# A change to a kernel

A Trainium2 kernel in Tile. Each change is traced through the code before it is run; then its result is given, and at the end why.

## The inputs

From the reference program:

~~~python
D_MODEL = 1024
BATCH = 1
SEQ = 256
DEPTH = 2
HEAD_DIM = 64
A_HEADS = 6
A_WIDTH = A_HEADS * HEAD_DIM
B_Q_HEADS = 6
B_KV_HEADS = 2
B_WIDTH = B_Q_HEADS * HEAD_DIM
B_KV_WIDTH = B_KV_HEADS * HEAD_DIM
C_HEADS = 4
C_WIDTH = C_HEADS * HEAD_DIM
D_MIX = A_WIDTH + B_WIDTH + C_WIDTH
IN_SPLITS = (3 * A_WIDTH, A_WIDTH, 2 * A_HEADS, 2 * A_HEADS,
             B_WIDTH, B_KV_WIDTH, B_KV_WIDTH,
             2 * C_WIDTH, C_WIDTH, C_WIDTH, C_WIDTH)
D_IN = sum(IN_SPLITS)
CONV_K = 5
GDN_CHUNK = 64
HGRN_CHUNK = 64
Q_BLOCK = 128
GRID_W = 64
ROPE_AXIS_DIM = HEAD_DIM // 2
ROPE_THETA = 10000.0
MEM_TOKENS = 256
X_HEADS = 4
X_HEAD_DIM = D_MODEL // X_HEADS
D_FF = 2816
N_EXPERTS = 8
TOP_K = 2
D_FF_EXPERT = 3584
MOE_BLOCK = 128
N_DENSE = (DEPTH + 1) // 2
N_MOE = DEPTH // 2
DN_ALPHA = (2 * DEPTH) ** 0.25
DN_BETA = (8 * DEPTH) ** -0.25
LN_EPS = 1e-5
RMS_EPS = 1e-6
kernel_name = 'hybrid_parallel_heads_deepnorm_encoder'
~~~

The reference program's inputs, by name, type and shape:

~~~text
x: float32 [1, 256, 1024]
mem: float32 [1, 256, 1024]
w_in: float32 [2, 1024, 3480]
conv_w: float32 [2, 5, 1152]
gdn_a_log: float32 [2, 2, 6]
gdn_dt_bias: float32 [2, 2, 6]
gdn_norm_w: float32 [2, 64]
q_norm_w: float32 [2, 64]
k_norm_w: float32 [2, 64]
hgrn_lb_logits: float32 [2, 256]
hgrn_norm_w: float32 [2, 64]
w_out: float32 [2, 1024, 1024]
ln1_g: float32 [2, 1024]
ln1_b: float32 [2, 1024]
xq: float32 [2, 1024, 1024]
xk: float32 [2, 1024, 1024]
xv: float32 [2, 1024, 1024]
xo: float32 [2, 1024, 1024]
ln2_g: float32 [2, 1024]
ln2_b: float32 [2, 1024]
ffn_wg: float32 [1, 1024, 2816]
ffn_wu: float32 [1, 1024, 2816]
ffn_wd: float32 [1, 2816, 1024]
moe_router: float32 [1, 1024, 8]
moe_wg: float32 [1, 8, 1024, 3584]
moe_wu: float32 [1, 8, 1024, 3584]
moe_wd: float32 [1, 8, 3584, 1024]
ln3_g: float32 [2, 1024]
ln3_b: float32 [2, 1024]
~~~

## The kernel

This version passes the check below. Parts that the changes do not touch are left out, as marked.

~~~python
import math
from contextlib import ExitStack, contextmanager
import numpy as np
import concourse.bass as bass
import concourse.tile as tile
from concourse import mybir
from concourse._compat import with_exitstack
F32 = mybir.dt.float32
F32R = mybir.dt.float32r
I32 = mybir.dt.int32
U32 = mybir.dt.uint32
AF = mybir.ActivationFunctionType
OP = mybir.AluOpType
AX = mybir.AxisListType
PSUM = bass.MemoryType.PSUM
P = 128
D = 1024
KT = D // P
S = 256
NH = S // P
L = 2
HD = 64
AH, AW = 6, 384
CH, CW = 4, 256
D_IN = 3480
D_FF = 2816
NE = 8
FE = 3584
XH = 4
ALPHA = (2 * L) ** 0.25
LN_EPS = 1e-5
RMS_EPS = 1e-6
NRAW = 5
LEVELS = (16, 8, 4, 2, 1)
def _constants():
# ... lines 36 to 39 left out
    parts = {}
# ... lines 41 to 47 left out
    parts["iotas"] = np.concatenate([np.tile(p[None, :], (P, 1)), np.tile(NE - np.arange(NE)[None, :], (P, 1))], 1)
# ... lines 49 to 52 left out
    hm, pm = [], []
# ... lines 54 to 75 left out
    ang = np.stack([(tok // 64).astype(np.float32)[:, None] * inv,
                    (tok % 64).astype(np.float32)[:, None] * inv], 1).astype(np.float64)
    cos, sin = np.cos(ang), np.sin(ang)
    ct = np.stack([cos, cos], 2).reshape(NH, P, 64).transpose(1, 0, 2)
    st = np.stack([-sin, sin], 2).reshape(NH, P, 64).transpose(1, 0, 2)
    parts["cos"], parts["sin"] = ct, st
    cols, where = [], {}
    at = 0
    for k, v in parts.items():
        v = np.asarray(v, np.float32).reshape(P, -1)
        where[k] = (at, v.shape[1])
        at += v.shape[1]
        cols.append(v)
    return np.concatenate(cols, 1), where
def _vec(a, n, **k):
    return a
@with_exitstack
def tile_encoder(ctx: ExitStack, tc: tile.TileContext, a: dict, out: bass.AP, cw: dict, dbg=None, stop=None):
    nc = tc.nc
    V, A, G, T, SY = nc.vector, nc.scalar, nc.gpsimd, nc.tensor, nc.sync
    R_ = lambda ap: ap.bitcast(F32)
    def D_(name, ap):
        if dbg is not None and name in dbg:
            SY.dma_start(dbg[name], ap)
    con = ctx.enter_context(tc.tile_pool(name="con", bufs=1))
    act = ctx.enter_context(tc.tile_pool(name="act", bufs=1))
    psa = ctx.enter_context(tc.tile_pool(name="psa", bufs=4, space=PSUM))
    psb = ctx.enter_context(tc.tile_pool(name="psb", bufs=4, space=PSUM))
    A.preload_act_table_set("natural_log_exp_and_others")
    def bank(pool, tag, name, dt=F32):
        return pool.tile([P, 512], dt, name=name, tag=tag)
    def small(name, shape):
        n, w = cw[name]
        t = con.tile([P, w], F32, name="c_" + name)
        A.dma_start(t, a["consts"][:, n:n + w])
        return t
    ident = small("ident", None)
    strict = small("strict", None).rearrange("p (d j) -> p d j", d=2)
    incl = small("incl", None).rearrange("p (d j) -> p d j", d=2)
    tri = small("tri", None).rearrange("p (d j) -> p d j", d=2)
    blk64 = small("blk64", None)
    before = small("before", None)
    iotas = small("iotas", None)
    i32 = small("i32", None)
    sl32 = small("sl32", None).rearrange("p (d j) -> p d j", d=2)
    pm = small("pm", None).rearrange("p (l j) -> p l j", l=6)
    cost = small("cos", None).rearrange("p (h j) -> p h j", h=2)
    sint = small("sin", None).rearrange("p (h j) -> p h j", h=2)
    n0, w0 = cw["hm"]
    n1, w1 = cw["strict32"]
    hm = con.tile([P, w0 + w1], F32R, name="hm")
    with tc.tile_pool(name="tmp0", bufs=1) as tmp0:
        hmr = tmp0.tile([P, w0 + w1], F32, name="hmr")
        A.dma_start(hmr, a["consts"][:, n0:n0 + w0 + w1])
        V.tensor_copy(hm, hmr)
    strict32 = hm[:, w0:].rearrange("p (d j) -> p d j", d=2)
    hm = hm[:, :w0].rearrange("p (d l j) -> p d l j", d=2, l=6)
    ones = con.tile([P, P], F32, name="ones")
    G.memset(ones, 1.0)
    kc = con.tile([P, 4], F32, name="kc")
# ... lines 136 to 138 left out
    G.memset(kc[:, 3:4], LN_EPS)
    eps_b, l8_b, z_b, lne_b = (kc[:, i:i + 1] for i in range(4))
    rows = con.tile([P, L, 280], F32, name="rows")
    A.dma_start(rows, a["rows"][None].to_broadcast([P, L, 280]))
    cwt = con.tile([P, L, 9, 5], F32, name="cwt")
    A.dma_start(cwt, a["conv"].rearrange("l p f k -> p l f k"))
    rth = con.tile([P, KT, NE], F32R, name="rth")
    rtl = con.tile([P, KT, NE], F32R, name="rtl")
    nega = con.tile([P, L, 12], F32, name="nega")
    lb = con.tile([P, 2, CW], F32, name="lb")
    A.activation(nega, rows[:, :, 0:12], AF.Exp)
    V.tensor_scalar(nega, nega, -1.0, None, op0=OP.mult)
    with tc.tile_pool(name="tmp1", bufs=1) as tmp1:
        rt = tmp1.tile([P, KT, NE], F32, name="rt")
        A.dma_start(rt, a["moe_router"][0].rearrange("(k p) e -> p k e", p=P))
        V.tensor_copy(rth, rt)
        V.tensor_sub(rtl, rt, R_(rth))
        lbt = tmp1.tile([P, 2, CW], F32, name="lbt")
        A.dma_start(lbt, a["lbl"][None].to_broadcast([P, 2, CW]))
        V.tensor_max(lb[:, 0], lbt[:, 0], lbt[:, 1])
        V.tensor_sub(lbt[:, 0], lbt[:, 0], lb[:, 0])
        V.tensor_sub(lbt[:, 1], lbt[:, 1], lb[:, 0])
        A.activation(lbt, lbt, AF.Exp)
        V.tensor_add(lb[:, 0], lbt[:, 0], lbt[:, 1])
        V.reciprocal(lb[:, 1], lb[:, 0])
        V.tensor_mul(lb[:, 0], lbt[:, 1], lb[:, 1])
        V.tensor_scalar(lb[:, 1], lb[:, 0], -1.0, 1.0, op0=OP.mult, op1=OP.add)
    x = act.tile([P, NH, D], F32, name="x")
    A.dma_start(x, a["x"].rearrange("(h p) d -> p h d", p=P))
    def opT(name):
        return (act.tile([P, KT, S], F32R, name=name + "h", tag="opTh"),
                act.tile([P, KT, S], F32R, name=name + "l", tag="opTl"))
    wst = ctx.enter_context(ExitStack())
    rawp = [wst.enter_context(tc.tile_pool(name="WR", bufs=2))]
    split = [None]
    ln_end = []
    @contextmanager
    def weights(name, bufs=2, side="left"):
        if split[0] is not None:
            yield
            return
        with tc.tile_pool(name="W" + name, bufs=bufs, side=side, reuse_waits="tile") as pool:
            split[0] = pool
            yield
            split[0] = None
    def wload(src, n0, n1, late=()):
        n = n0 * n1
        W = split[0]
        raw = rawp[0].tile([P, 2048], F32, name="wr")
        SY.dma_start(raw[:, :n].rearrange("p (a b) -> p a b", a=n0), src)
        h = W.tile([P, 2048], F32R, name="wh")
        l = W.tile([P, 2048], F32R, name="wl")
        c = n // 2
        with ExitStack() as es:
            for i in late:
                es.enter_context(tc.issue_after(i.ins))
            for s in (slice(0, c), slice(c, n)):
                A.activation(h[:, s], raw[:, s], AF.Copy)
                V.tensor_sub(l[:, s], raw[:, s], R_(h[:, s]))
        v = lambda t: t[:, :n].rearrange("p (a b) -> p a b", a=n0)
        return v(h), v(l)
    def run(steps):
        for _ in steps:
            pass
    def together(*parts):
        done = [0.0] * len(parts)
        live = list(range(len(parts)))
        while live:
            i = min(live, key=lambda i: done[i])
            try:
                done[i] = next(parts[i])
            except StopIteration:
                live.remove(i)
    def proj_feat(*args):
        run(proj_feat_steps(*args))
    def proj_tok(*args):
        run(proj_tok_steps(*args))
    def proj_feat_steps(src, c0, ncol, xh, xl, evac):
        wv = src.rearrange("(k p) n -> p k n", p=P)
        for c in range(0, ncol, 256):
            w = min(256, ncol - c)
            wh, wl = wload(wv[:, :, c0 + c:c0 + c + w], KT, w)
            for f in range(w // P):
                ps = bank(psb, "pb", "ps_f")
                fs = slice(f * P, (f + 1) * P)
                for k in range(KT):
                    T.matmul(ps[:, :S], wh[:, k, fs], xh[:, k, :], start=k == 0, stop=False)
                    T.matmul(ps[:, :S], wh[:, k, fs], xl[:, k, :], start=False, stop=False)
                    T.matmul(ps[:, :S], wl[:, k, fs], xh[:, k, :], start=False, stop=k == KT - 1)
                    yield
                evac(c // P + f, ps[:, :S])
    def proj_tok_steps(src, c0, w, xh, xl, evac):
        wv = src.rearrange("(k p) n -> p k n", p=P)
        pss = [bank(psb, "pb", "ps_t") for _ in range(NH)]
# ... lines 233 to 242 left out
        for hf in range(NH):
            evac(hf, pss[hf][:, :w])
    def evac_split(h, l, ps):
        return A.activation(h, ps, AF.Copy), V.tensor_sub(l, ps, R_(h))
    def rms_rstd(dst, ss, n, bias=None):
        A.activation(dst, ss, AF.Ln, bias=eps_b, scale=1.0 / n)
        A.activation(dst, dst, AF.Exp, scale=-0.5, bias=z_b if bias is None else bias)
    def slots(pool, tag, size, bufs):
        def g(name, dims, dt=F32):
            n = math.prod(dims)
            assert n <= size
            t = pool.tile([P, size], dt, name=name, tag=tag, bufs=bufs)[:, :n]
            if len(dims) == 1:
                return t
            names = [f"d{i}" for i in range(len(dims))]
            return t.rearrange(f"p ({' '.join(names)}) -> p {' '.join(names)}",
                               **{k: v for k, v in zip(names[1:], dims[1:])})
        return g
    def log_sig(dst, src):
        A.activation(dst, src, AF.Exp, scale=-1.0)
        A.activation(dst, dst, AF.Ln, bias=1.0)
    def sigm(dst, src):
        log_sig(dst, src)
        A.activation(dst, dst, AF.Exp, scale=-1.0)
    def mixer(l, xh, xl, kctx, xctx):
        wi = a["w_in"][l]
        with tc.tile_pool(name=f"mx{l}", bufs=1) as M, ExitStack() as mctx:
            M1 = mctx.enter_context(tc.tile_pool(name=f"mw{l}", bufs=1))
            g2 = slots(M, "g2", 512, 4)
            g_ = slots(M, "a15", AW, 22)
            wctx = ExitStack()
            wctx.enter_context(weights(f"m{l}", side="right"))
            cpad = M1.tile([P, 9, S + 4], F32, name="cpad", tag="big")
            G.memset(cpad[:, :, 0:2], 0.0)
            G.memset(cpad[:, :, S + 2:S + 4], 0.0)
            qs = M.tile([P, 9, S], F32, name="qs")
            def ev_conv(f, ps):
                A.activation(cpad[:, f, 2:S + 2], ps, AF.Copy)
                cv = cwt[:, l, f]
                V.tensor_scalar(qs[:, f], cpad[:, f, 0:S], cv[:, 0:1], None, op0=OP.mult)
                for t in range(1, 5):
                    V.scalar_tensor_tensor(qs[:, f], cpad[:, f, t:t + S], cv[:, t:t + 1], qs[:, f],
                                           op0=OP.mult, op1=OP.add)
                sgm = g2("sgm", (S,))
                sigm(sgm, qs[:, f])
                V.tensor_mul(qs[:, f], qs[:, f], sgm)
            def A1():
                beta = M.tile([P, NH, 12], F32, name="beta")
                ld = M.tile([P, NH, 12], F32, name="ld")
                dt = M.tile([P, 3, NH, 12], F32, name="dt")
# ... lines 293 to 323 left out
                ef = M.tile([P, NH, 2, 12], F32, name="ef")
                cdp = M.tile([P, 4, 2, 3], F32, name="cdp")
                ldm = M.tile([P, NH, 2, 12], F32, name="ldm")
# ... lines 327 to 344 left out
                fb = M.tile([P, NH, 12], F32, name="fb")
# ... lines 346 to 379 left out
                small_t = lambda nm, bufs: M1.tile([P, AH, 32], F32, name=nm, bufs=bufs)
                pview = lambda nm: bank(psa, "pa", nm)[:, :192].rearrange("p (h i) -> p h i", h=AH)
                U, Tt = {}, {}
                rb = M1.tile([P, 32, 32], F32, name="rb")
                rt = M1.tile([P, 32, 32], F32, name="rt32")
                wm = M1.tile([P, 32, 32], F32, name="wm")
                tm = M1.tile([P, 256], F32, name="tm32")
# ... lines 387 to 407 left out
                wb = M1.tile([P, 32, 32], F32, name="rb")
# ... lines 409 to 415 left out
                for ch in chains:
# ... lines 417 to 423 left out
                    Y = small_t("Y", 4)
# ... lines 425 to 436 left out
            def A2(k_t, v_t, beta, ef, cdp, fb, AT, U64, col_b):
                n_mm = [0]
                def mm(*args, **kw):
                    n_mm[0] += 1
                    T.matmul(*args, **kw)
# ... lines 442 to 473 left out
                for step in range(4):
                    for d in range(2):
# ... lines 476 to 495 left out
                        s_new = M.tile([P, 3, 64], F32, name="sa", bufs=6)
# ... lines 497 to 502 left out
                for hf in range(NH):
# ... lines 504 to 538 left out
                    for f in range(3):
                        T.transpose(ps[:, f * P:(f + 1) * P], oa[:, 2 * f:2 * f + 2].rearrange("p h d -> p (h d)"), ident)
                    o = (slice(None), slice(0, 3), slice(hf * P, hf * P + P))
                    evac_split(mh[o], ml[o], ps[:, :AW].rearrange("p (f t) -> p f t", f=3))
            proj_feat(wi, 0, 3 * AW, xh, xl, ev_conv)
            zs = [g_("zs", (AH, HD)) for _ in range(NH)]
            bd = M.tile([P, NH, 24], F32, name="bd")
            def ev_z(hf, ps):
                V.tensor_copy(bd[:, hf], ps[:, AW:AW + 24])
                z = ps[:, :AW].rearrange("p (h d) -> p h d", h=AH)
                sigm(zs[hf], z)
                V.tensor_mul(zs[hf], zs[hf], z)
            proj_tok(wi, 3 * AW, AW + 24, xh, xl, ev_z)
            a1 = A1()
            c2 = slots(M1, "c2", 512, 6)
            qc = c2("qc", (2, S))
            def ev_q(f, ps):
                sgm = g2("sgm", (S,))
                sigm(sgm, ps)
                V.scalar_tensor_tensor(qc[:, f], sgm, 0.125, ps, op0=OP.mult, op1=OP.mult)
            sg = [c2("sg", (2, CW)) for _ in range(NH)]
            ci = c2("ci", (NH, CW))
            vb = M1.tile([P, NH, 2, HD], F32, name="vb")
            cg = c2("cg", (NH, CW))
            def ev_c0(hf, ps):
                V.tensor_copy(vb[:, hf].rearrange("p h d -> p (h d)"), ps[:, 0:128])
                log_sig(sg[hf][:, 0], ps[:, 128:384])
            def ev_c1(hf, ps):
                log_sig(sg[hf][:, 1], ps[:, 0:256])
                V.tensor_copy(ci[:, hf], ps[:, 256:512])
            proj_tok(wi, 2072, 384, xh, xl, ev_c0)
            proj_tok(wi, 2456, 512, xh, xl, ev_c1)
            proj_feat(wi, 2968, CW, xh, xl, ev_q)
            proj_tok(wi, 3224, 256, xh, xl, lambda hf, ps: sigm(cg[:, hf], ps))
            qk = [M1.tile([P, 8, HD], F32, name="qk", bufs=2) for _ in range(NH)]
            proj_tok(wi, 1560, 512, xh, xl,
                     lambda hf, ps: A.activation(qk[hf], ps.rearrange("p (h d) -> p h d", h=8), AF.Copy))
            wctx.close()
            M2 = mctx.enter_context(tc.tile_pool(name=f"my{l}", bufs=1))
            mh, ml = opT("mix")
            mixer_c(l, M, M1, M2, sg, qc, ci, cg, mh, ml)
            mixer_b(l, M, M2, g2, qk, vb, mh, ml)
            mctx.close()
            kv = kctx.enter_context(tc.tile_pool(name=f"kv{l}", bufs=1, side="right", reuse_waits="tile"))
            kx = kv.tile([P, KT, S], F32, name="kx")
            vx = kv.tile([P, NH, D], F32, name="vx")
            xctx.enter_context(weights(f"k{l}", side="right"))
            with tc.tile_pool(name=f"me{l}", bufs=1, side="right", reuse_waits="tile") as ME:
                together(A2(*a1), memory_kv(l, ME, kx, vx))
        return mh, ml, kx, vx
    def memory_kv(l, ME, kx, vx):
        memh = ME.tile([P, KT, S], F32R, name="memh")
        meml = ME.tile([P, KT, S], F32R, name="meml")
        mr = rawp[0].tile([P, 2048], F32, name="wr").rearrange("p (k t) -> p k t", k=KT)
        SY.dma_start(mr, a["memT"].rearrange("(k p) t -> p k t", p=P))
        for k0 in (0, 4):
            evac_split(memh[:, k0:k0 + 4], meml[:, k0:k0 + 4], mr[:, k0:k0 + 4])
        n = 0
        for _ in proj_feat_steps(a["xk"][l], 0, D, memh, meml, lambda f, ps: A.activation(kx[:, f], ps, AF.Copy)):
            n += 1
            yield n / 128
        for c in range(2):
            for _ in proj_tok_steps(a["xv"][l], c * 512, 512, memh, meml,
                                    lambda hf, ps: A.activation(vx[:, hf, c * 512:c * 512 + 512], ps, AF.Copy)):
                n += 2
                yield n / 128
    def head_norm(M, o, nh, gate, tag):
        sq = M.tile([P, nh, HD], F32, name="sq" + tag, bufs=1)
        A.activation(sq, o, AF.Square)
        ss = M.tile([P, 2, nh], F32, name="ss" + tag, bufs=2)
        V.tensor_reduce(ss[:, 0], sq, axis=AX.X, op=OP.add)
        rms_rstd(ss[:, 1], ss[:, 0], HD)
        V.tensor_mul(o, o, ss[:, 1, :, None].to_broadcast([P, nh, HD]))
        V.tensor_mul(o, o, gate)
    def softmax_rows(M, ps, n, scale, pt):
        st = M.tile([P, 3, n], F32, name="sm", bufs=3)
        V.tensor_reduce(st[:, 0], ps, axis=AX.X, op=OP.max)
        V.tensor_scalar(st[:, 0], st[:, 0], -scale, None, op0=OP.mult)
        for i in range(n):
            A.activation(pt[:, i], ps[:, i], AF.Exp, scale=scale, bias=st[:, 0, i:i + 1], accum_out=st[:, 1, i:i + 1])
        V.reciprocal(st[:, 2], st[:, 1])
        for i in range(n):
            V.tensor_scalar(pt[:, i], pt[:, i], st[:, 2, i:i + 1], None, op0=OP.mult)
    def mixer_b(l, M, M2, g_, qk, vb, mh, ml):
        qkT = [M2.tile([P, 2, S], F32, name="qkT", bufs=2) for _ in range(2)]
        for hf in range(NH):
            q = qk[hf]
            rt = g_("rt", (8, HD))
            A.activation(rt, q, AF.Square)
            ss = M.tile([P, 2, 8], F32, name="ssb", bufs=2)
            V.tensor_reduce(ss[:, 0], rt, axis=AX.X, op=OP.add)
            rms_rstd(ss[:, 1], ss[:, 0], HD)
            V.tensor_mul(q, q, ss[:, 1, :, None].to_broadcast([P, 8, HD]))
            G.tensor_mul(q[:, 0:6], q[:, 0:6], rows[:, l, None, 88:152].to_broadcast([P, 6, HD]))
            G.tensor_mul(q[:, 6:8], q[:, 6:8], rows[:, l, None, 152:216].to_broadcast([P, 2, HD]))
            sw = g_("sw", (8, 2, 2, 16))
            qv = q.rearrange("p h (a b f) -> p h a b f", a=2, b=2)
            sv = sint[:, hf].rearrange("p (a b f) -> p a b f", a=2, b=2)
            for a_ in range(2):
                for b in range(2):
                    V.tensor_mul(sw[:, :, a_, b], qv[:, :, a_, 1 - b], sv[:, a_, b, None, :].to_broadcast([P, 8, 16]))
            V.tensor_mul(q, q, cost[:, hf, None, :].to_broadcast([P, 8, HD]))
            swf = sw.rearrange("p h a b f -> p h (a b f)")
            ro = rt[:, 0:6].rearrange("p (t e) d -> p t e d", e=2)
            for e in range(2):
                V.tensor_add(ro[:, :, e], q[:, 3 * e:3 * e + 3], swf[:, 3 * e:3 * e + 3])
            V.tensor_add(rt[:, 6:8], q[:, 6:8], swf[:, 6:8])
            ps = bank(psb, "pb", "ps_qT").rearrange("p (f t) -> p f t", f=4)
            for f in range(4):
                T.transpose(ps[:, f], rt[:, 2 * f:2 * f + 2].rearrange("p h d -> p (h d)"), ident)
            for i in range(2):
                A.activation(qkT[i][:, :, hf * P:hf * P + P], ps[:, 2 * i:2 * i + 2], AF.Copy)
        for t in range(3):
            for e in range(2):
                h = e * 3 + t
                r = slice(e * 64, e * 64 + 64)
                PT = g_("PT", (2, S))
                ps = bank(psb, "pb", "ps_sc").rearrange("p (h k) -> p h k", h=2)
                for hf in range(NH):
                    T.matmul(ps[:, hf], qkT[t // 2][r, t % 2, hf * P:hf * P + P], qkT[1][r, 1, :], start=True, stop=True)
                pt = g_("pt", (2, S))
                softmax_rows(M, ps, 2, 0.125, pt)
                pp = bank(psb, "pb", "ps_PT").rearrange("p (k q) -> p k q", k=2)
                for hf in range(NH):
                    for k in range(2):
                        T.transpose(pp[:, k, hf * P:hf * P + P], pt[:, hf, k * P:k * P + P], ident)
                A.activation(PT, pp, AF.Copy)
                po = bank(psb, "pb", "ps_ob")
                oe = slice((h % 2) * 64, (h % 2) * 64 + 64)
                for k in range(2):
                    T.matmul(po[oe, :S], vb[:, k, e, :], PT[:, k, :], start=k == 0, stop=k == 1)
                evac_split(mh[oe, 3 + h // 2, :], ml[oe, 3 + h // 2, :], po[oe, :S])
    def mixer_c(l, MS, MX, M, sg, qc, ci, cg, mh, ml):
        g_ = slots(M, "c", 512, 11)
        kf, lfh, lfl = [], [], []
        for hf in range(NH):
            sl = g_("sl", (2, CW))
            A.activation(sl, sg[hf], AF.Exp, scale=-1.0)
            if l > 0:
                V.tensor_mul(sl, sl, lb[:, 1, None, :].to_broadcast([P, 2, CW]))
                V.tensor_add(sl, sl, lb[:, 0, None, :].to_broadcast([P, 2, CW]))
                A.activation(sg[hf], sl, AF.Ln)
            else:
# ... lines 682 to 684 left out
            lfh.append(M.tile([P, 2, CW], F32R, name="lfh", bufs=2))
            lfl.append(M.tile([P, 2, CW], F32R, name="lfl", bufs=2))
# ... lines 687 to 690 left out
        for hf in range(NH):
# ... lines 692 to 697 left out
        ks = g_("ks", (2, S))
        V.tensor_add(ks, kT[0], kT[1])
        qd = [g_("qd", (2, S)) for _ in range(2)]
        cd = [M.tile([P, 2, 8], F32, name="cd", bufs=2) for _ in range(2)]
        pa = g_("pa", (NH, CH, 32))
        for hf in range(NH):
            tok = slice(hf * P, hf * P + P)
            X = MX.tile([P, 2, 6, 2, P], F32, name="X", tag="big")
            for d in range(2):
                for hp in range(2):
                    for l0 in (0, 3):
                        ps = bank(psb, "pb", "ps_X")[:, :AW]
                        rhs = hm[:, d, l0:l0 + 3].rearrange("p l t -> p (l t)")
                        fs = slice(hp * P, hp * P + P)
                        T.matmul(ps, lfh[hf][:, d, fs], rhs, start=True, stop=False)
                        T.matmul(ps, lfl[hf][:, d, fs], rhs, start=False, stop=True)
                        A.activation(X[:, d, l0:l0 + 3, hp], ps.rearrange("p (l t) -> p l t", l=3), AF.Exp)
            kx, qx = (rawp[0].tile([P, 2048], F32, name="wr")[:, :1280].rearrange("p (l h t) -> p l h t", l=5, h=2)
                      for _ in range(2))
            for li, h in enumerate(LEVELS):
                bv = lambda t: t.rearrange("p h (b two t) -> p h b two t", two=2, t=h)
                for d in range(2):
                    V.tensor_mul(bv(kx[:, li])[:, :, :, d], bv(X[:, d, li])[:, :, :, d], bv(kT[d][:, :, tok])[:, :, :, d])
                    G.tensor_mul(bv(qx[:, li])[:, :, :, 1 - d], bv(X[:, d, li])[:, :, :, 1 - d],
                                 bv(qc[:, :, tok])[:, :, :, 1 - d])
            for d in range(2):
# ... lines 724 to 742 left out
        SA = {}
# ... lines 744 to 769 left out
        for hf in range(NH):
# ... lines 771 to 797 left out
    def gains(l, i, pool, tag):
        lp = pool.tile([P, 2, D], F32, name=tag)
        A.dma_start(lp, a["lnp"][l, 2 * i:2 * i + 2][None].to_broadcast([P, 2, D]))
        return lp
    def resid_ln(l, i, pool, srcs, final=None, rows_ready=None, lp=None):
        lp = lp or gains(l, i, pool, "lp")
        st = act.tile([P, NH, 2, 6], F32, name="bst", bufs=2)
        mv = act.tile([P, NH, 4], F32, name="mv", bufs=2)
        def add(hf, c, ps, first=True):
            xs = x[:, hf, c * 512:c * 512 + 512]
            if first:
                V.scalar_tensor_tensor(xs, xs, ALPHA, ps, op0=OP.mult, op1=OP.add)
            else:
                V.tensor_add(xs, xs, ps)
        th, tl = opT("xT") if final is None else (None, None)
        def norm(hf):
            for c in range(2):
                V.bn_stats(st[:, hf, c], x[:, hf, c * 512:c * 512 + 512])
            V.bn_aggr(mv[:, hf, 0:2], st[:, hf])
            A.activation(mv[:, hf, 2:3], mv[:, hf, 1:2], AF.Ln, bias=lne_b)
            A.activation(mv[:, hf, 2:3], mv[:, hf, 2:3], AF.Exp, scale=-0.5, bias=z_b)
            for c in range(2):
                cs = slice(c * 512, c * 512 + 512)
                V.scalar_tensor_tensor(x[:, hf, cs], x[:, hf, cs], mv[:, hf, 0:1], lp[:, 0, cs], op0=OP.subtract, op1=OP.mult)
                V.scalar_tensor_tensor(x[:, hf, cs], x[:, hf, cs], mv[:, hf, 2:3], lp[:, 1, cs], op0=OP.mult, op1=OP.add)
                if final is not None:
                    final(hf, c)
                    continue
                ps = bank(psb, "pb", "ps_xT").rearrange("p (k t) -> p k t", k=4)
                for k in range(4):
                    T.transpose(ps[:, k, :], x[:, hf, (4 * c + k) * P:(4 * c + k + 1) * P], ident)
                o = (slice(None), slice(4 * c, 4 * c + 4), slice(hf * P, (hf + 1) * P))
                ln_end[:] = evac_split(th[o], tl[o], ps)
        srcs(add, norm)
        if rows_ready is not None:
            for hf in range(NH):
                rows_ready(hf)
        return th, tl
    def tok_out(w, xh, xl):
        def srcs(add, norm):
            proj_tok(w, 0, 512, xh, xl, lambda hf, ps: add(hf, 0, ps))
            wv = w.rearrange("(k p) n -> p k n", p=P)
            ws = [wload(wv[:, kh * 4:kh * 4 + 4, 512:1024], 4, 512) for kh in range(2)]
            for hf in range(NH):
                ps = bank(psb, "pb", "ps_t")
                ts = slice(hf * P, (hf + 1) * P)
                for k in range(KT):
                    wh, wl = ws[k // 4]
                    T.matmul(ps, xh[:, k, ts], wh[:, k % 4], start=k == 0, stop=False)
                    T.matmul(ps, xh[:, k, ts], wl[:, k % 4], start=False, stop=False)
                    T.matmul(ps, xl[:, k, ts], wh[:, k % 4], start=False, stop=k == KT - 1)
                add(hf, 1, ps)
            for hf in range(NH):
                norm(hf)
        return srcs
    def cross(l, mh, ml, kx, vx, rows_pool=None):
        with tc.tile_pool(name=f"cx{l}", bufs=1, reuse_waits="tile") as C, weights(f"c{l}", 4):
            qx = C.tile([P, KT, S], F32, name="qx", tag="qx")
            xh, xl = resid_ln(l, 0, C, tok_out(a["w_out"][l], mh, ml))
            oh, ol = opT("ox")
            def probs(h):
                ps = bank(psa, "pa", "ps_xs").rearrange("p (q k) -> p q k", q=2)
                for hf in range(NH):
                    for k in range(2):
                        T.matmul(ps[:, hf], qx[:, 2 * h + k, hf * P:hf * P + P], kx[:, 2 * h + k, :],
                                 start=k == 0, stop=k == 1)
                pt = C.tile([P, NH, S], F32, name="pt", tag="pt", bufs=2)
                softmax_rows(C, ps, NH, 1.0 / 16, pt)
                return pt
            def values(h, pt):
                pp = bank(psa, "pa", "ps_xp").rearrange("p (k q) -> p k q", k=2)
                for hf in range(NH):
                    for k in range(2):
                        T.transpose(pp[:, k, hf * P:hf * P + P], pt[:, hf, k * P:k * P + P], ident)
                PT = C.tile([P, 2, S], F32, name="PT", bufs=2)
                A.activation(PT, pp, AF.Copy)
                po = bank(psa, "pa", "ps_xo").rearrange("p (f q) -> p f q", f=2)
                for f in range(2):
                    fs = slice((2 * h + f) * P, (2 * h + f + 1) * P)
                    for k in range(2):
                        T.matmul(po[:, f], vx[:, k, fs], PT[:, k, :], start=k == 0, stop=k == 1)
                evac_split(oh[:, 2 * h:2 * h + 2], ol[:, 2 * h:2 * h + 2], po)
            pt = None
            for h in range(XH):
                proj_feat(a["xq"][l], h * 256, 256, xh, xl,
                          lambda f, ps: A.activation(qx[:, 2 * h + f], ps, AF.Copy))
                if h:
                    values(h - 1, pt)
                pt = probs(h)
            values(XH - 1, pt)
            if l < L - 1:
                return resid_ln(l, 1, C, tok_out(a["xo"][l], oh, ol))
            tok = [rows_pool.tile([P, NH, D], F32R, name=n) for n in ("xtokh", "xtokl")]
            def ready(hf):
                A.activation(tok[0][:, hf], x[:, hf], AF.Copy)
                V.tensor_sub(tok[1][:, hf], x[:, hf], R_(tok[0][:, hf]))
                G.tensor_scalar(x[:, hf], x[:, hf], ALPHA, None, op0=OP.mult)
            return resid_ln(l, 1, C, tok_out(a["xo"][l], oh, ol), rows_ready=ready), tok
    def ffn(l, i, xh, xl):
        with tc.tile_pool(name=f"ff{l}", bufs=1) as FP, weights(f"f{l}", 4):
            wg = a["ffn_wg"][i].rearrange("(k p) n -> p k n", p=P)
            wu = a["ffn_wu"][i].rearrange("(k p) n -> p k n", p=P)
            wd = a["ffn_wd"][i].rearrange("(k p) n -> p k n", p=P)
            nch = D_FF // 256
            def srcs(add, norm):
# ... lines 903 to 921 left out
                for c in range(nch):
                    hh = FP.tile([P, 2, S], F32R, name="hh", bufs=3)
                    hl = FP.tile([P, 2, S], F32R, name="hl", bufs=3)
                    gs = FP.tile([P, 2, S], F32, name="gs", bufs=2)
# ... lines 926 to 943 left out
                down(*prev)
            return resid_ln(l, 2, FP, srcs)
    def moe(l, i, xh, xl, xth, xtl):
        wgs, wus, wds = a["moe_wg"][i], a["moe_wu"][i], a["moe_wd"][i]
        with tc.tile_pool(name="mo", bufs=1) as O:
            pr = bank(psb, "pb", "ps_rt")
            for k in range(KT):
                T.matmul(pr[0:NE, :S], rth[:, k], xh[:, k], start=k == 0, stop=False)
                T.matmul(pr[0:NE, :S], rth[:, k], xl[:, k], start=False, stop=False)
                T.matmul(pr[0:NE, :S], rtl[:, k], xh[:, k], start=False, stop=k == KT - 1)
            lgT = O.tile([P, S], F32, name="lgT")
            V.tensor_copy(lgT[0:NE], pr[0:NE, :S])
            ps = bank(psb, "pb", "ps_r")
            pl = ps[:, :2 * NE].rearrange("p (h e) -> p h e", h=NH)
            for hf in range(NH):
                T.transpose(pl[:, hf], lgT[0:NE, hf * P:hf * P + P], ident[0:NE, 0:NE])
            sm = lambda nm: O.tile([P, NH, NE], F32, name=nm)
            bc = lambda ap: ap[:, :, None].to_broadcast([P, NH, NE])
            lg, eq, oh1, oh2, gate, sel = (sm(n) for n in ("lg", "eq", "oh1", "oh2", "gate", "sel"))
            m = O.tile([P, 6, NH], F32, name="m12")
# ... lines 964 to 989 left out
            cnt = O.tile([P, NE + 1], F32, name="cnt")
# ... lines 991 to 993 left out
            cnti = O.tile([P, NE + 1], I32, name="cnti")
# ... lines 995 to 999 left out
            def gather(es, sl):
                n = len(es)
                pd = O.tile([P, NH, 2, P], F32R, name="pd")
# ... lines 1003 to 1009 left out
                for part, src in (("h", xth), ("l", xtl)):
                    if turn[0]:
                        g = O.tile([P, KT, 2, P], F32R, name="xg" + part, tag="xg" + part)
                    else:
                        g = act.tile([P, KT, S], F32R, name="xg" + part, tag="opT" + part).rearrange("p k (j t) -> p k j t", j=2)
# ... lines 1015 to 1024 left out
            def expert_run(pairs, sl, late=False):
                NC = FE // 512
                pend = []
                def gate_up(e, gh, gl, c, late=False):
# ... lines 1029 to 1041 left out
                    hs = O.tile([P, 512], F32, name="hs", bufs=2)
# ... lines 1043 to 1045 left out
                def down(e, c, hs, ye):
# ... lines 1047 to 1050 left out
                    hh = O.tile([P, 4, P], F32R, name="hh", bufs=2)
                    hl = O.tile([P, 4, P], F32R, name="hl", bufs=2)
# ... lines 1053 to 1062 left out
                def combine(e, ye):
                    ys = O.tile([P, D], F32, name="ys", bufs=1)
                    pg = O.tile([P, NH, P], F32, name="pg", bufs=1)
# ... lines 1066 to 1071 left out
                    pgT = O.tile([P, S], F32, name="pgT", bufs=1)
# ... lines 1073 to 1081 left out
                def flush():
                    e, c, hs, ye = pend.pop()
                    if c == 0:
                        ye[:] = [bank(psb, "pb", "ps_ye") for _ in range(2)]
                    down(e, c, hs, ye)
                    if c == NC - 1:
                        combine(e, ye)
# ... lines 1089 to 1103 left out
            with tc.If(big > P):
                for e in range(NE):
                    ce = nc.values_load(cnti[0:1, e:e + 1], min_val=0, max_val=S)
                    with tc.If(ce > P):
                        expert_run([[e]], slot2)
            A.preload_act_table_set("natural_log_exp_and_others")
            def last(add, norm):
                for hf in range(NH):
                    norm(hf)
            resid_ln(l, 2, O, last, lp=gains(l, 2, rawp[0], "wr"), final=lambda hf, c: SY.dma_start(
                out[hf * P:(hf + 1) * P, c * 512:c * 512 + 512], x[:, hf, c * 512:c * 512 + 512]))
    xh, xl = opT("x0")
    with tc.tile_pool(name="xin", bufs=1) as xin:
        xt = xin.tile([P, KT, S], F32, name="xt")
        SY.dma_start(xt, a["xT"].rearrange("(k p) t -> p k t", p=P))
        for k0 in (0, 4):
            evac_split(xh[:, k0:k0 + 4], xl[:, k0:k0 + 4], xt[:, k0:k0 + 4])
    for l in range(L):
        xctx = ctx.enter_context(ExitStack())
        kctx = ctx.enter_context(ExitStack())
        mh, ml, kx, vx = mixer(l, xh, xl, kctx, xctx)
        xctx.close()
        if l == L - 1:
            wst.close()
            rawp[0] = ctx.enter_context(tc.tile_pool(name="WR2", bufs=NRAW))
            split[0] = ctx.enter_context(tc.tile_pool(name="W2", bufs=4))
            rows_pool = ctx.enter_context(tc.tile_pool(name="xtok", bufs=1))
            (xh, xl), tok = cross(l, mh, ml, kx, vx, rows_pool)
        else:
            xh, xl = cross(l, mh, ml, kx, vx)
        kctx.close()
        D_(f"ln2_{l}", x)
        if l % 2 == 0:
            xh, xl = ffn(l, l // 2, xh, xl)
            D_(f"ln3_{l}", x)
            if stop == l:
# ... lines 1140 to 1145 left out
    rows = np.concatenate([f["gdn_a_log"].reshape(L, 12), f["gdn_dt_bias"].reshape(L, 12), f["gdn_norm_w"],
                           f["q_norm_w"], f["k_norm_w"], f["hgrn_norm_w"]], 1)
# ... lines 1148 to 1156 left out
def kernel(**inputs):
# ... lines 1158 to 1162 left out
    for name, arr in arrays.items():
        feeds[f"in_{name}_dram"] = arr
        aps[name] = nc.dram_tensor(f"in_{name}_dram", arr.shape, mybir.dt.from_np(arr.dtype), kind="ExternalInput").ap()
    out = nc.dram_tensor("out_0_dram", (S, D), F32, kind="ExternalOutput").ap()
# ... lines 1167 to 1171 left out
~~~

## The check

Each version is built for the chip and then run in the instruction-level simulator with its race detector on. The run must end, and the outputs must be finite and agree with the reference within bounds. A version can fail by a data race, a semaphore race, a deadlock, NaN or inf, wrong values, a read of memory that it has not written, or a refusal by the build. The simulator fills memory that was never written with NaN and refuses most reads of bytes that still belong to an earlier tile. Tile gives a tile its slot at its first write; tiles of one tag take their slots in the order in which the code first writes them, while other ready work may be reordered; a deadlock over slots is found when the kernel is built. The race detector takes semaphore waits and drains, with what follows from them, as order. Queue order serves between TensorE's matmuls and transposes, except in the row-tile case below; on another engine it does not order a compute instruction's write after an earlier compute instruction's read, whatever the distance. It also counts as data races, when nothing orders them, two engines on one PSUM bank and 32-partition quadrant, reads included; two matmuls from different row tiles of one tiling mode into one bank and quadrant; and two Pool instructions in which different Q7 cores both read or both write the same 16 partitions, the cores being counted from each operand's start partition. A wait on an engine's compute instruction covers its earlier compute instructions. Most reads of SBUF or PSUM bytes last written under another tensor's name are refused, padding included.

## Change 1, to the kernel above

~~~diff
--- before.py
+++ after.py
@@ -79,6 +79,8 @@
     ct = np.stack([cos, cos], 2).reshape(NH, P, 64).transpose(1, 0, 2)
     st = np.stack([-sin, sin], 2).reshape(NH, P, 64).transpose(1, 0, 2)
     parts["cos"], parts["sin"] = ct, st
+    for k in ("hm", "strict32"):
+        parts[k] = parts.pop(k)
     cols, where = [], {}
     at = 0
     for k, v in parts.items():
@@ -104,32 +106,27 @@
     A.preload_act_table_set("natural_log_exp_and_others")
     def bank(pool, tag, name, dt=F32):
         return pool.tile([P, 512], dt, name=name, tag=tag)
-    def small(name, shape):
+    c_all = con.tile([P, cw["hm"][0]], F32, name="consts")
+    def small(name):
         n, w = cw[name]
-        t = con.tile([P, w], F32, name="c_" + name)
-        A.dma_start(t, a["consts"][:, n:n + w])
-        return t
-    ident = small("ident", None)
-    strict = small("strict", None).rearrange("p (d j) -> p d j", d=2)
-    incl = small("incl", None).rearrange("p (d j) -> p d j", d=2)
-    tri = small("tri", None).rearrange("p (d j) -> p d j", d=2)
-    blk64 = small("blk64", None)
-    before = small("before", None)
-    iotas = small("iotas", None)
-    i32 = small("i32", None)
-    sl32 = small("sl32", None).rearrange("p (d j) -> p d j", d=2)
-    pm = small("pm", None).rearrange("p (l j) -> p l j", l=6)
-    cost = small("cos", None).rearrange("p (h j) -> p h j", h=2)
-    sint = small("sin", None).rearrange("p (h j) -> p h j", h=2)
+        return c_all[:, n:n + w]
+    ident = small("ident")
+    strict = small("strict").rearrange("p (d j) -> p d j", d=2)
+    incl = small("incl").rearrange("p (d j) -> p d j", d=2)
+    tri = small("tri").rearrange("p (d j) -> p d j", d=2)
+    blk64 = small("blk64")
+    before = small("before")
+    iotas = small("iotas")
+    i32 = small("i32")
+    sl32 = small("sl32").rearrange("p (d j) -> p d j", d=2)
+    pm = small("pm").rearrange("p (l j) -> p l j", l=6)
+    cost = small("cos").rearrange("p (h j) -> p h j", h=2)
+    sint = small("sin").rearrange("p (h j) -> p h j", h=2)
     n0, w0 = cw["hm"]
     n1, w1 = cw["strict32"]
-    hm = con.tile([P, w0 + w1], F32R, name="hm")
-    with tc.tile_pool(name="tmp0", bufs=1) as tmp0:
-        hmr = tmp0.tile([P, w0 + w1], F32, name="hmr")
-        A.dma_start(hmr, a["consts"][:, n0:n0 + w0 + w1])
-        V.tensor_copy(hm, hmr)
-    strict32 = hm[:, w0:].rearrange("p (d j) -> p d j", d=2)
-    hm = hm[:, :w0].rearrange("p (d l j) -> p d l j", d=2, l=6)
+    hm_all = con.tile([P, w0 + w1], F32R, name="hm")
+    strict32 = hm_all[:, w0:].rearrange("p (d j) -> p d j", d=2)
+    hm = hm_all[:, :w0].rearrange("p (d l j) -> p d l j", d=2, l=6)
     ones = con.tile([P, P], F32, name="ones")
     G.memset(ones, 1.0)
     kc = con.tile([P, 4], F32, name="kc")
@@ -139,22 +136,31 @@
     G.memset(kc[:, 3:4], LN_EPS)
     eps_b, l8_b, z_b, lne_b = (kc[:, i:i + 1] for i in range(4))
     rows = con.tile([P, L, 280], F32, name="rows")
-    A.dma_start(rows, a["rows"][None].to_broadcast([P, L, 280]))
     cwt = con.tile([P, L, 9, 5], F32, name="cwt")
-    A.dma_start(cwt, a["conv"].rearrange("l p f k -> p l f k"))
     rth = con.tile([P, KT, NE], F32R, name="rth")
     rtl = con.tile([P, KT, NE], F32R, name="rtl")
     nega = con.tile([P, L, 12], F32, name="nega")
     lb = con.tile([P, 2, CW], F32, name="lb")
-    A.activation(nega, rows[:, :, 0:12], AF.Exp)
-    V.tensor_scalar(nega, nega, -1.0, None, op0=OP.mult)
-    with tc.tile_pool(name="tmp1", bufs=1) as tmp1:
-        rt = tmp1.tile([P, KT, NE], F32, name="rt")
-        A.dma_start(rt, a["moe_router"][0].rearrange("(k p) e -> p k e", p=P))
+    x = act.tile([P, NH, D], F32, name="x")
+    def load_first():
+        SY.dma_start(cwt, a["conv"].rearrange("l p f k -> p l f k"))
+        SY.dma_start(c_all, a["consts"][:, 0:n0])
+        SY.dma_start(rows, a["rows"][None].to_broadcast([P, L, 280]))
+        A.activation(nega, rows[:, :, 0:12], AF.Exp)
+        V.tensor_scalar(nega, nega, -1.0, None, op0=OP.mult)
+    def load_rest(M):
+        SY.dma_start(x, a["x"].rearrange("(h p) d -> p h d", p=P))
+        w = (w0 + w1) // 2
+        for i, nm in enumerate(("rt32", "wm")):
+            t = M.tile([P, 32, 32], F32, name=nm).rearrange("p a b -> p (a b)")[:, :w]
+            SY.dma_start(t, a["consts"][:, n0 + i * w:n0 + i * w + w])
+            V.tensor_copy(hm_all[:, i * w:i * w + w], t)
+        rt = M.tile([P, 256], F32, name="tm32")[:, :KT * NE].rearrange("p (k e) -> p k e", k=KT)
+        SY.dma_start(rt, a["moe_router"][0].rearrange("(k p) e -> p k e", p=P))
         V.tensor_copy(rth, rt)
         V.tensor_sub(rtl, rt, R_(rth))
-        lbt = tmp1.tile([P, 2, CW], F32, name="lbt")
-        A.dma_start(lbt, a["lbl"][None].to_broadcast([P, 2, CW]))
+        lbt = M.tile([P, 32, 32], F32, name="rb").rearrange("p a b -> p (a b)")[:, :2 * CW].rearrange("p (i c) -> p i c", i=2)
+        SY.dma_start(lbt, a["lbl"][None].to_broadcast([P, 2, CW]))
         V.tensor_max(lb[:, 0], lbt[:, 0], lbt[:, 1])
         V.tensor_sub(lbt[:, 0], lbt[:, 0], lb[:, 0])
         V.tensor_sub(lbt[:, 1], lbt[:, 1], lb[:, 0])
@@ -163,28 +169,26 @@
         V.reciprocal(lb[:, 1], lb[:, 0])
         V.tensor_mul(lb[:, 0], lbt[:, 1], lb[:, 1])
         V.tensor_scalar(lb[:, 1], lb[:, 0], -1.0, 1.0, op0=OP.mult, op1=OP.add)
-    x = act.tile([P, NH, D], F32, name="x")
-    A.dma_start(x, a["x"].rearrange("(h p) d -> p h d", p=P))
     def opT(name):
         return (act.tile([P, KT, S], F32R, name=name + "h", tag="opTh"),
                 act.tile([P, KT, S], F32R, name=name + "l", tag="opTl"))
+    ln_end = []
     wst = ctx.enter_context(ExitStack())
-    rawp = [wst.enter_context(tc.tile_pool(name="WR", bufs=2))]
-    split = [None]
-    ln_end = []
+    raws, parts = [], []
+    def rotate(ring):
+        ring.append(ring.pop(0))
+        return ring[-1]
     @contextmanager
-    def weights(name, bufs=2, side="left"):
-        if split[0] is not None:
+    def weights(name, bufs=2, side="left", ring=parts):
+        with tc.tile_pool(name="W" + name, bufs=bufs, side=side, reuse_waits="tile") as pool:
+            ring += [pool] * bufs
             yield
-            return
-        with tc.tile_pool(name="W" + name, bufs=bufs, side=side, reuse_waits="tile") as pool:
-            split[0] = pool
-            yield
-            split[0] = None
+            ring[:] = [r for r in ring if r is not pool]
+    ctx.enter_context(weights("r", 2, ring=raws))
     def wload(src, n0, n1, late=()):
         n = n0 * n1
-        W = split[0]
-        raw = rawp[0].tile([P, 2048], F32, name="wr")
+        W = rotate(parts)
+        raw = rotate(raws).tile([P, 2048], F32, name="wr")
         SY.dma_start(raw[:, :n].rearrange("p (a b) -> p a b", a=n0), src)
         h = W.tile([P, 2048], F32R, name="wh")
         l = W.tile([P, 2048], F32R, name="wl")
@@ -264,14 +268,12 @@
     def sigm(dst, src):
         log_sig(dst, src)
         A.activation(dst, dst, AF.Exp, scale=-1.0)
-    def mixer(l, xh, xl, kctx, xctx):
+    def mixer(l, xh, xl, kctx):
         wi = a["w_in"][l]
-        with tc.tile_pool(name=f"mx{l}", bufs=1) as M, ExitStack() as mctx:
-            M1 = mctx.enter_context(tc.tile_pool(name=f"mw{l}", bufs=1))
+        with tc.tile_pool(name=f"mx{l}", bufs=1, reuse_waits="tile") as M, ExitStack() as mctx:
+            M1 = mctx.enter_context(tc.tile_pool(name=f"mw{l}", bufs=1, reuse_waits="tile"))
             g2 = slots(M, "g2", 512, 4)
-            g_ = slots(M, "a15", AW, 22)
-            wctx = ExitStack()
-            wctx.enter_context(weights(f"m{l}", side="right"))
+            g_ = slots(M, "a15", AW, 21)
             cpad = M1.tile([P, 9, S + 4], F32, name="cpad", tag="big")
             G.memset(cpad[:, :, 0:2], 0.0)
             G.memset(cpad[:, :, S + 2:S + 4], 0.0)
@@ -540,7 +542,11 @@
                         T.transpose(ps[:, f * P:(f + 1) * P], oa[:, 2 * f:2 * f + 2].rearrange("p h d -> p (h d)"), ident)
                     o = (slice(None), slice(0, 3), slice(hf * P, hf * P + P))
                     evac_split(mh[o], ml[o], ps[:, :AW].rearrange("p (f t) -> p f t", f=3))
-            proj_feat(wi, 0, 3 * AW, xh, xl, ev_conv)
+            pf = proj_feat_steps(wi, 0, 3 * AW, xh, xl, ev_conv)
+            if l == 0:
+                next(pf)
+                load_first()
+            run(pf)
             zs = [g_("zs", (AH, HD)) for _ in range(NH)]
             bd = M.tile([P, NH, 24], F32, name="bd")
             def ev_z(hf, ps):
@@ -549,6 +555,8 @@
                 sigm(zs[hf], z)
                 V.tensor_mul(zs[hf], zs[hf], z)
             proj_tok(wi, 3 * AW, AW + 24, xh, xl, ev_z)
+            if l == 0:
+                load_rest(M1)
             a1 = A1()
             c2 = slots(M1, "c2", 512, 6)
             qc = c2("qc", (2, S))
@@ -558,7 +566,7 @@
                 V.scalar_tensor_tensor(qc[:, f], sgm, 0.125, ps, op0=OP.mult, op1=OP.mult)
             sg = [c2("sg", (2, CW)) for _ in range(NH)]
             ci = c2("ci", (NH, CW))
-            vb = M1.tile([P, NH, 2, HD], F32, name="vb")
+            vb = M.tile([P, NH, 2, HD], F32, name="vb")
             cg = c2("cg", (NH, CW))
             def ev_c0(hf, ps):
                 V.tensor_copy(vb[:, hf].rearrange("p h d -> p (h d)"), ps[:, 0:128])
@@ -570,26 +578,25 @@
             proj_tok(wi, 2456, 512, xh, xl, ev_c1)
             proj_feat(wi, 2968, CW, xh, xl, ev_q)
             proj_tok(wi, 3224, 256, xh, xl, lambda hf, ps: sigm(cg[:, hf], ps))
-            qk = [M1.tile([P, 8, HD], F32, name="qk", bufs=2) for _ in range(NH)]
+            qk = [M.tile([P, 8, HD], F32, name="qk", bufs=2) for _ in range(NH)]
             proj_tok(wi, 1560, 512, xh, xl,
                      lambda hf, ps: A.activation(qk[hf], ps.rearrange("p (h d) -> p h d", h=8), AF.Copy))
-            wctx.close()
-            M2 = mctx.enter_context(tc.tile_pool(name=f"my{l}", bufs=1))
+            wst.close()
+            M2 = mctx.enter_context(tc.tile_pool(name=f"my{l}", bufs=1, reuse_waits="tile"))
             mh, ml = opT("mix")
             mixer_c(l, M, M1, M2, sg, qc, ci, cg, mh, ml)
-            mixer_b(l, M, M2, g2, qk, vb, mh, ml)
             mctx.close()
+            wst.enter_context(weights(f"k{l}", side="right"))
             kv = kctx.enter_context(tc.tile_pool(name=f"kv{l}", bufs=1, side="right", reuse_waits="tile"))
             kx = kv.tile([P, KT, S], F32, name="kx")
             vx = kv.tile([P, NH, D], F32, name="vx")
-            xctx.enter_context(weights(f"k{l}", side="right"))
             with tc.tile_pool(name=f"me{l}", bufs=1, side="right", reuse_waits="tile") as ME:
-                together(A2(*a1), memory_kv(l, ME, kx, vx))
+                together(A2(*a1), mixer_b(l, M, g2, qk, vb, mh, ml), memory_kv(l, ME, kx, vx))
         return mh, ml, kx, vx
     def memory_kv(l, ME, kx, vx):
         memh = ME.tile([P, KT, S], F32R, name="memh")
         meml = ME.tile([P, KT, S], F32R, name="meml")
-        mr = rawp[0].tile([P, 2048], F32, name="wr").rearrange("p (k t) -> p k t", k=KT)
+        mr = rotate(raws).tile([P, 2048], F32, name="wr").rearrange("p (k t) -> p k t", k=KT)
         SY.dma_start(mr, a["memT"].rearrange("(k p) t -> p k t", p=P))
         for k0 in (0, 4):
             evac_split(memh[:, k0:k0 + 4], meml[:, k0:k0 + 4], mr[:, k0:k0 + 4])
@@ -619,8 +626,8 @@
         V.reciprocal(st[:, 2], st[:, 1])
         for i in range(n):
             V.tensor_scalar(pt[:, i], pt[:, i], st[:, 2, i:i + 1], None, op0=OP.mult)
-    def mixer_b(l, M, M2, g_, qk, vb, mh, ml):
-        qkT = [M2.tile([P, 2, S], F32, name="qkT", bufs=2) for _ in range(2)]
+    def mixer_b(l, M, g_, qk, vb, mh, ml):
+        qkT = [M.tile([P, 2, S], F32, name="qkT", bufs=2) for _ in range(2)]
         for hf in range(NH):
             q = qk[hf]
             rt = g_("rt", (8, HD))
@@ -656,6 +663,7 @@
                 ps = bank(psb, "pb", "ps_sc").rearrange("p (h k) -> p h k", h=2)
                 for hf in range(NH):
                     T.matmul(ps[:, hf], qkT[t // 2][r, t % 2, hf * P:hf * P + P], qkT[1][r, 1, :], start=True, stop=True)
+                yield (e + 2 * t + 0.33) / 6
                 pt = g_("pt", (2, S))
                 softmax_rows(M, ps, 2, 0.125, pt)
                 pp = bank(psb, "pb", "ps_PT").rearrange("p (k q) -> p k q", k=2)
@@ -663,11 +671,13 @@
                     for k in range(2):
                         T.transpose(pp[:, k, hf * P:hf * P + P], pt[:, hf, k * P:k * P + P], ident)
                 A.activation(PT, pp, AF.Copy)
+                yield (e + 2 * t + 0.67) / 6
                 po = bank(psb, "pb", "ps_ob")
                 oe = slice((h % 2) * 64, (h % 2) * 64 + 64)
                 for k in range(2):
                     T.matmul(po[oe, :S], vb[:, k, e, :], PT[:, k, :], start=k == 0, stop=k == 1)
                 evac_split(mh[oe, 3 + h // 2, :], ml[oe, 3 + h // 2, :], po[oe, :S])
+                yield (e + 2 * t + 1) / 6
     def mixer_c(l, MS, MX, M, sg, qc, ci, cg, mh, ml):
         g_ = slots(M, "c", 512, 11)
         kf, lfh, lfl = [], [], []
@@ -712,7 +722,7 @@
                         T.matmul(ps, lfh[hf][:, d, fs], rhs, start=True, stop=False)
                         T.matmul(ps, lfl[hf][:, d, fs], rhs, start=False, stop=True)
                         A.activation(X[:, d, l0:l0 + 3, hp], ps.rearrange("p (l t) -> p l t", l=3), AF.Exp)
-            kx, qx = (rawp[0].tile([P, 2048], F32, name="wr")[:, :1280].rearrange("p (l h t) -> p l h t", l=5, h=2)
+            kx, qx = (rotate(raws).tile([P, 2048], F32, name="wr")[:, :1280].rearrange("p (l h t) -> p l h t", l=5, h=2)
                       for _ in range(2))
             for li, h in enumerate(LEVELS):
                 bv = lambda t: t.rearrange("p h (b two t) -> p h b two t", two=2, t=h)
@@ -851,7 +861,9 @@
                 norm(hf)
         return srcs
     def cross(l, mh, ml, kx, vx, rows_pool=None):
-        with tc.tile_pool(name=f"cx{l}", bufs=1, reuse_waits="tile") as C, weights(f"c{l}", 4):
+        with tc.tile_pool(name=f"cx{l}", bufs=1, reuse_waits="tile") as C, ExitStack() as es:
+            if l < L - 1:
+                es.enter_context(weights(f"c{l}"))
             qx = C.tile([P, KT, S], F32, name="qx", tag="qx")
             xh, xl = resid_ln(l, 0, C, tok_out(a["w_out"][l], mh, ml))
             oh, ol = opT("ox")
@@ -894,7 +906,7 @@
                 G.tensor_scalar(x[:, hf], x[:, hf], ALPHA, None, op0=OP.mult)
             return resid_ln(l, 1, C, tok_out(a["xo"][l], oh, ol), rows_ready=ready), tok
     def ffn(l, i, xh, xl):
-        with tc.tile_pool(name=f"ff{l}", bufs=1) as FP, weights(f"f{l}", 4):
+        with tc.tile_pool(name=f"ff{l}", bufs=1, reuse_waits="tile") as FP, weights(f"f{l}"):
             wg = a["ffn_wg"][i].rearrange("(k p) n -> p k n", p=P)
             wu = a["ffn_wu"][i].rearrange("(k p) n -> p k n", p=P)
             wd = a["ffn_wd"][i].rearrange("(k p) n -> p k n", p=P)
@@ -945,7 +957,7 @@
             return resid_ln(l, 2, FP, srcs)
     def moe(l, i, xh, xl, xth, xtl):
         wgs, wus, wds = a["moe_wg"][i], a["moe_wu"][i], a["moe_wd"][i]
-        with tc.tile_pool(name="mo", bufs=1) as O:
+        with tc.tile_pool(name="mo", bufs=1, reuse_waits="tile") as O:
             pr = bank(psb, "pb", "ps_rt")
             for k in range(KT):
                 T.matmul(pr[0:NE, :S], rth[:, k], xh[:, k], start=k == 0, stop=False)
@@ -1110,24 +1122,23 @@
             def last(add, norm):
                 for hf in range(NH):
                     norm(hf)
-            resid_ln(l, 2, O, last, lp=gains(l, 2, rawp[0], "wr"), final=lambda hf, c: SY.dma_start(
+            resid_ln(l, 2, O, last, lp=gains(l, 2, rotate(raws), "wr"), final=lambda hf, c: SY.dma_start(
                 out[hf * P:(hf + 1) * P, c * 512:c * 512 + 512], x[:, hf, c * 512:c * 512 + 512]))
     xh, xl = opT("x0")
     with tc.tile_pool(name="xin", bufs=1) as xin:
         xt = xin.tile([P, KT, S], F32, name="xt")
-        SY.dma_start(xt, a["xT"].rearrange("(k p) t -> p k t", p=P))
         for k0 in (0, 4):
-            evac_split(xh[:, k0:k0 + 4], xl[:, k0:k0 + 4], xt[:, k0:k0 + 4])
+            ks = slice(k0, k0 + 4)
+            SY.dma_start(xt[:, ks], a["xT"].rearrange("(k p) t -> p k t", p=P)[:, ks])
+            evac_split(xh[:, ks], xl[:, ks], xt[:, ks])
+    wst.enter_context(weights("a", side="right"))
     for l in range(L):
-        xctx = ctx.enter_context(ExitStack())
         kctx = ctx.enter_context(ExitStack())
-        mh, ml, kx, vx = mixer(l, xh, xl, kctx, xctx)
-        xctx.close()
+        mh, ml, kx, vx = mixer(l, xh, xl, kctx)
         if l == L - 1:
-            wst.close()
-            rawp[0] = ctx.enter_context(tc.tile_pool(name="WR2", bufs=NRAW))
-            split[0] = ctx.enter_context(tc.tile_pool(name="W2", bufs=4))
-            rows_pool = ctx.enter_context(tc.tile_pool(name="xtok", bufs=1))
+            ctx.enter_context(weights("r2", NRAW - 2, ring=raws))
+            ctx.enter_context(weights("2"))
+            rows_pool = ctx.enter_context(tc.tile_pool(name="xtok", bufs=1, reuse_waits="tile"))
             (xh, xl), tok = cross(l, mh, ml, kx, vx, rows_pool)
         else:
             xh, xl = cross(l, mh, ml, kx, vx)
~~~

### Trace

1. Hunks in order.
   - `_constants`: `hm` and `strict32` move to the end of `parts`.
   - Constants: one tile `c_all` replaces twelve; `hm_all` loses its temporary.
   - `load_first` and `load_rest(M)` take over the start loads, with staging in tags `rt32`, `wm`, `tm32`, `rb`.
   - Rings `raws` and `parts`, with `rotate`, replace `rawp` and `split`.
   - Mixer: `a15` goes 22 to 21; `vb`, `qk`, `qkT` move to `M`; load calls are added; `wst.close()` replaces `wctx.close()`.
   - `mixer_b` becomes a generator, run beside A2 and `memory_kv`.
   - `cross`, `ffn`, `moe`: pool arguments and ring use.
   - Driver: `xt` in halves, weight pools handed on, `r2` and `2` at the last layer.

2. Constant layout. `parts[k] = parts.pop(k)` for `hm`, then `strict32`, leaves those two last and adjacent. `cw["hm"][0]` is therefore the summed width of everything before, and `a["consts"][:, 0:n0]` covers every name passed to `small`. `hm` is viewed as d=2, l=6 and sliced as three levels giving 384 columns, so each level is 128 and w0 = 1536. Offsets come from the same dictionary order as the array. The layout closes.

3. Are the constants written before their readers? Before `load_first` the code runs the x0 split, memsets of `cpad`, and `next(pf)`: one `wload` and the three matmuls of k=0. None reads `c_all`, `rows` or `cwt`. The first `evac` comes after k=7, so `ev_conv` reads `cwt` only after its DMA in code order. Its `sigm` uses an immediate bias. `ev_z` uses no constant. `nega` is computed behind the `rows` DMA. Every `c_all` reader printed (transposes by `ident`, `cost`, `sint`) is later, and Tile inserts the semaphore.

4. `load_rest(M1)` precedes `A1()`. It writes `x`, `hm_all`, `rth`, `rtl`, `lb`. Their printed readers are in `mixer_c`, `cross` and `moe`; A1's `strict32` use, if any, also follows. Staging for hm: w = (1536 + w1)/2; with `strict32` at 256 columns that is 896, within 1024 elements. The slices 0:w and w:2w fill `hm_all` exactly for even w1, which `d=2` forces. `tm32` needs 64 of 256; `rb` needs 512 of 1024. `V.tensor_copy` still produces the F32R rounding as before.

5. Staging tags shared with A1. Does A1 then read foreign bytes or wait in a circle? `rt32` is first written by the DMA, read by one copy, then free; A1's tile takes the slot at its later first write. The same holds for `wm`, `tm32`, `rb`. No staging reader depends on an A1 write, so there is no cycle. A1 already had to write what it reads, since unwritten bytes were NaN. Layer 1 skips the calls. Closed.

6. Rings. `ring=parts` binds the list itself, and both `+=` and the slice assignment mutate it. With [a, a], successive `wload`s use pool a's two slots. In `cross(0)` the ring is [k, k, c, c]; any four consecutive loads take two from each pool, the same capacity as four slots, so `tok_out` holding two weights fits. `raws` is [r, r], later [r, r, r2, r2, r2] with NRAW-2 = 3: five slots in all, as before. `kx, qx` in `mixer_c` take the two r slots. `gains` with [P, 2, D] is 2048 elements, the same size.

7. Pool nesting. Right side, layer 0: `a` opens; `wst.close()` pops it; then k0, kv0, me0 open. me0 closes, then kv0 by `kctx.close()`, leaving k0 for `ffn` and the layer 1 projections. There `wst.close()` pops k0 with nothing above it; k1 and kv1 follow. On the left, r lies below `xin`, which closes before mx0; r2, 2 and xtok open after mx1 closes. Final exit runs in reverse on each side. The ring is empty only while `mixer_c` runs, and its printed lines call no `wload`. An emptied ExitStack accepts new entries.

8. Space. `vb` 1 KiB, `qk` 4, `qkT` 4 move into `M`; one a15 slot of 1.5 goes, so `M` grows 7.5 KiB. With M1 and M2 both open the sum falls 1.5 KiB. In the A2 phase k (32), kv (16) and me (16) make 64, now `M` + 71.5. The projection phase in the passing code had weights 32 plus M1: big 12, c2 12, three 4 KiB scratch tiles, `tm32` 1, `vb` and `qk` 5, which is `M` + 74 before `small_t`. It fitted, so this one does. `cross` and `ffn` keep 64 KiB of weights, and the last layer 40 + 64.

9. Lifetimes over `mctx.close()`. `mixer_b` now runs after M1 and M2 are freed. It reads `qk`, `vb`, `qkT` and its small tiles, all in `M`, which stays open through `together`. `mh`, `ml` are in `act`. `sg`, `qc`, `ci`, `cg` end with `mixer_c`. A2's operands already crossed this close. No stale read arises.

10. Does interleaving deadlock PSUM tag `pb` (four banks)? At its first yield `mixer_b` holds `ps_sc`; `pp` is evacuated before the second yield and `po` before the third. So it holds one. `memory_kv` holds one in feature steps, two in token steps. That is three, leaving one; A2's own use is partly left out. In `g2` (four slots) `pt` dies before the second yield and only `PT` crosses it; the prelude needs `rt` and `sw`, without a yield. A2's use of `g2` and the 21 a15 slots cannot be counted on the printed lines.

11. Interleaved TensorE work. Scores use partitions 0-63 or 64-127 for K, hence two row tiles, but each head has its own bank tile; reuse waits for the softmax readers. The PSUM page of the Trainium skill warns that engines must be kept apart by bank and quadrant; `evac_split` makes V read `po` after A writes `h`, so those two reads are ordered. `mh` writes are columns 3-5 here, 0-2 in A2: disjoint.

12. DMA issue moves from A to SY. Both are hardware queues per the Trainium skill's DMA page, with no cast in any of these loads. Completion is by Tile's semaphores, not queue order. The `xt` halves are each written before their own split. Legal and ordered.

13. Weighing. The riskiest new access is `mixer_b` reading `vb` and `qk` after `mctx.close()`; `vb = M.tile(...)` and `qk = [M.tile(...)` close it. What remains is a slot deadlock through uncounted a15 or `g2` use, a possibility without a printed cycle. The forecast is a pass.

Verdict before the run: it passes the check (chance of passing: 80 in 100).

### Result

The version passed the check.

## Why change 1 passed

A near version read memory that it had not written, or went out of bounds:

~~~text
RuntimeError: Attempt to read data for sbuf tensor cwt_78 (id: 11) accessed memory that's uninitialized
~~~

From that version to this one:

~~~diff
--- before.py
+++ after.py
@@ -545,6 +545,5 @@
             pf = proj_feat_steps(wi, 0, 3 * AW, xh, xl, ev_conv)
             if l == 0:
-                for _ in range(2 * KT + 1):
-                    next(pf)
+                next(pf)
                 load_first()
             run(pf)
~~~

The easiest place to break was the delayed constant load. `load_first()` issues the DMA that fills `cwt`, and `ev_conv` reads it through `cv = cwt[:, l, f]`. Tile follows the order in which the code is traced, so the DMA must be traced before the first `evac`.

In `proj_feat_steps` the `yield` stands inside the k loop and `evac` after it. One `next(pf)` runs `wload` and the three matmuls of k = 0, then stops. `load_first()` follows, and only `run(pf)` goes on to k = 7 and `evac`, so every `ev_conv` finds `cwt` written.

The near version called `next(pf)` 2 * KT + 1 = 17 times. Each feature block yields 8 times, so call 9 runs `evac` for block 0 and call 17 runs it for block 1. Both came before `load_first()`, so the `V.tensor_scalar` and `V.scalar_tensor_tensor` that take `cv` had no earlier write to wait for. The message names exactly this: sbuf tensor `cwt_78`, uninitialized.

The rule, write before read in traced order, comes from the code and the checker's message. On a chip the same order would use whatever bytes lay in SBUF as convolution weights (not run).

The trace in hindsight. Step 3 decided it: it placed the first `evac` after k=7 and `load_first` after k=0, which is the near version's fault seen from the safe side. Step 13 nevertheless named the `vb` and `qk` move as riskiest.

Step 7 is false: "The ring is empty only while `mixer_c` runs". `parts` is also empty from its creation until `wst.enter_context(weights("a", side="right"))`, through the x0 split; no `wload` runs there. Step 4's list of printed readers leaves out `ffn`, whose `resid_ln` also reads `x`. Step 5's "The same holds" is too short: `tm32` is read by a copy and a subtraction, and `rb` by a chain that also writes it. Both conclusions stand, since `ffn` is later and Tile waits for every access.

Step 8's totals recount correctly (74 and 71.5 KiB), but it leaves out the projection phase, where `M` gains 7.5 KiB and M1 loses 5.

The pass settles what steps 8 and 10 left open: space, the 21 a15 slots, and `g2` and `pb` use. Steps 5, 9 and 10 rested partly on left-out lines of A1, A2 and `mixer_c`.

To carry over. When a load is moved behind the first steps of a generator, count the yields before its first evacuation callback, and check that the load is traced before any callback that reads the loaded tile.
